# A change to a kernel

A Trainium2 kernel in raw Bass. Each change is traced through the code before it is run; then its result is given, and at the end why.

## The inputs

From the reference program:

~~~python
D_MODEL = 1024
BATCH = 1
SEQ = 256
DEPTH = 1
DEC_BATCH = 8
DEC_SEQ = 1
PAST_LEN = 2048
PAGE_SIZE = 128
MLA_HEADS = 8
Q_LORA = 256
KV_LORA = 128
QK_NOPE = 128
QK_ROPE = 64
V_HEAD = 128
ROPE_THETA = 10000.0
ATTN_SCALE = (QK_NOPE + QK_ROPE) ** -0.5
Q_BLOCK = 128
GLA_HEADS = 4
GLA_DK = 128
GLA_DV = 256
GLA_RANK = 16
GLA_TAU = 16.0
GLA_CHUNK = 64
N_MEM = 256
MEM_HEADS = 4
MEM_HEAD_DIM = 128
N_EXPERTS = 32
TOP_K = 4
D_FF = 1024
SWIGLU_LIMIT = 7.0
SWIGLU_ALPHA = 1.702
EPS = 1e-6
MLA_V_WIDTH = MLA_HEADS * V_HEAD
GLA_K_WIDTH = GLA_HEADS * GLA_DK
GLA_V_WIDTH = GLA_HEADS * GLA_DV
MEM_WIDTH = MEM_HEADS * MEM_HEAD_DIM
IN_SPLITS = (Q_LORA, KV_LORA, QK_ROPE, GLA_K_WIDTH, GLA_K_WIDTH, GLA_V_WIDTH, GLA_V_WIDTH, GLA_RANK, D_MODEL, D_MODEL)
D_IN = Q_LORA + KV_LORA + QK_ROPE + 2 * GLA_K_WIDTH + 2 * GLA_V_WIDTH + GLA_RANK + 2 * D_MODEL
kernel_name = "hybrid_mla_gla_moe_decode_step"
~~~

The reference program's inputs, by name, type and shape:

~~~text
x_prompt: float32 [1, 256, 1024]
x_sample: float32 [8, 1, 1024]
cache_kv_latent: float32 [1, 160, 128, 128]
cache_k_rope: float32 [1, 160, 128, 64]
state_gla: float32 [1, 8, 4, 128, 256]
cache_mem_k: float32 [1, 8, 256, 4, 128]
cache_mem_v: float32 [1, 8, 256, 4, 128]
page_table: int32 [8, 16]
mem_prompt: float32 [1, 256, 1024]
g_attn: float32 [1, 1024]
w_in: float32 [1, 1024, 5584]
g_q: float32 [1, 256]
g_kv: float32 [1, 128]
w_uq: float32 [1, 256, 1536]
w_uk: float32 [1, 128, 8, 128]
w_uv: float32 [1, 128, 8, 128]
w_a2: float32 [1, 16, 512]
b_a: float32 [1, 512]
g_gla: float32 [1, 256]
w_o_mla: float32 [1, 1024, 1024]
w_o_gla: float32 [1, 1024, 1024]
w_out: float32 [1, 1024, 1024]
g_mem: float32 [1, 1024]
w_mk: float32 [1, 1024, 512]
w_mv: float32 [1, 1024, 512]
g_cross: float32 [1, 1024]
w_mq: float32 [1, 1024, 512]
w_mo: float32 [1, 512, 1024]
g_ffn: float32 [1, 1024]
w_router: float32 [1, 1024, 32]
b_router: float32 [1, 32]
w_gate_up: float32 [1, 32, 1024, 2048]
b_gate_up: float32 [1, 32, 2048]
w_down: float32 [1, 32, 1024, 1024]
b_down: float32 [1, 32, 1024]
g_final: float32 [1024]
~~~

## The kernel

This version passes the check below. Parts that the changes do not touch are left out, as marked.

~~~python
from contextlib import ExitStack
import numpy as np
import concourse.bass as bass
from concourse import mybir
ALU = mybir.AluOpType
ACT = mybir.ActivationFunctionType
F32 = mybir.dt.float32
I32 = mybir.dt.int32
U32 = mybir.dt.uint32
AX = mybir.AxisListType.X
P = 128
D = 1024
KC = D // P
PROMPT, SAMPLE = 256, 8
T = PROMPT + SAMPLE
TILES = [(0, 128), (128, 128), (256, 8)]
H_MLA, NOPE, ROPE, LORA = 8, 128, 64, 128
H_GLA, DK, DV, CH = 4, 128, 256, 64
NCH = PROMPT // CH
H_MEM, NMEM = 4, 256
NE, TOPK, DFF = 32, 4, 1024
# ... lines 22 to 34 left out
GAINS = {"g_attn": 0, "g_mem": 8, "g_cross": 16, "g_ffn": 24, "g_final": 32, "g_q": 40, "g_kv": 42, "g_gla": 43, "b_a": 45}
# ... lines 36 to 45 left out
MOE_END = 13352
# ... lines 47 to 86 left out
LIN = (["cq0", "cq1", "ckv", "kr", "rotk", "mk0"]
       + [f"qn{h}" for h in range(8)] + [f"qr{j}" for j in range(4)] + [f"rot{j}" for j in range(4)]
       + [f"ql{h}" for h in range(8)] + ["mk1", "qb", "own0", "own1", "rep0", "rep1", "mk2", "mk3", "mv0", "mv1"]
       + ["ga"] + EARLY[0:2] + [f"la{h}" for h in range(4)]
       + [n for h in range(8) for n in EARLY[2 + 2 * h:4 + 2 * h] + AT_UNIT.get(h, []) + [f"att{h}"]]
       + ["uv7", "gg0", "A0", "A1", "gg1", "gg2"] + [f"kv{n}" for n in range(4)] + ["gg3"] + [f"kv{n}" for n in range(4, 8)]
# ... lines 93 to 99 stand in the diff
BY_CHUNK = ()
TURN = (["gains0", "gains1", "uk0", "uk1"] + [f"m{c}" for c in range(8)]
# ... lines 102 to 108 stand in the diff
        ("uv", "uv7"), ("gg0", "gg3"), ("gg1", "gg7"), ("zm0", "zm3"), ("zm1", "zm7"), ("zg0", "zg3"), ("zg1", "zg7"),
        ("om0", "om3"), ("om1", "om7"), ("og0", "og3"), ("og1", "og7"), ("wo0", "wo3"), ("wo1", "wo7"), ("mq", "mq3"), ("mo", "mo7")]
RI = {n: i for i, (n, _) in enumerate(RING)}
# ... lines 112 to 120 left out
def build(nc, ins, outs, consts, gains):
    (x_prompt, x_sample, cache_lat, cache_rope, state_gla, mem_k_in, mem_v_in, page_table, mem_prompt, w_in,
# ... lines 123 to 126 left out
    with ctx:
        sems = {}
        def S(name):
            if name not in sems:
                sems[name] = ctx.enter_context(nc.semaphore("s_" + name))
            return sems[name]
# ... lines 133 to 142 left out
        A = sb("arena", ARENA)
# ... lines 144 to 149 left out
        ident, ones = con("ident"), con("ones")
# ... lines 151 to 155 left out
        def view(o, n, b=None):
            v = A[:, o:o + n]
            return v if b is None else v.rearrange("p (a b) -> p a b", b=b)
        X = ring[:, 4 * SLOT:6 * SLOT]
        def xview(o, n, b=None):
            v = X[:, o:o + n]
            return v if b is None else v.rearrange("p (a b) -> p a b", b=b)
# ... lines 163 to 170 left out
        big2, big3, big4, big5 = (view(4160 + 2112 * i, 2112, T) for i in range(4))
# ... lines 172 to 204 left out
        def lin_bank(name):
            return B[LI[name] % 4]
# ... lines 207 to 210 left out
        def turned(eng, name):
            eng.wait_ge(turn_sem(name), TI[name] // 2 + 1)
        def lin_done(eng, name):
            eng.wait_ge(S("product_out"), LI[name] + 1)
        def lin_full(eng, name):
            eng.wait_ge(S("product_full"), LI[name] + 1)
        def normed_done(eng, k):
            order = list(NORM_CHUNKS)
            eng.wait_ge(S("normed"), sum(NORM_CHUNKS[j] for j in order[:order.index(k) + 1]))
# ... lines 220 to 255 left out
        AT = xview(3072, 512).rearrange("p (c h t) -> p c h t", c=2, h=H_GLA)
# ... lines 257 to 268 left out
        o_tok = view(12608, 2048, D)
        silu_gg = big5
        gla_out = big4
# ... lines 272 to 284 stand in the diff
        def moe_buf(n, b=None):
            v = view(mo_[0], n, b)
            mo_[0] += n
# ... lines 288 to 299 left out
        eyes = moe_buf(36)
# ... lines 301 to 319 left out
        def hn_part(i):
            tt, g = ROWS[i]
            n = TILES[tt][1]
            src = row_bank(i)[0:n, :].rearrange("t (p k) -> t k p", k=KC)
# ... lines 324 to 327 left out
        def _(sp):
# ... lines 329 to 342 left out
            for n, (name, _) in enumerate(RING):
# ... lines 344 to 347 left out
                src, nk, cols = trunk[name]
                if name == "in_a":
                    dst = into(RING_SLOT[n], nk, cols)
                    sp.dma_start(dst[:, 0:KC // 2, :], src[:, 0:KC // 2, :]).then_inc(S("in_a_first_half"), 16)
                    sp.dma_start(dst[:, KC // 2:KC, :], src[:, KC // 2:KC, :]).then_inc(S(f"slot{RING_SLOT[n]}_loaded"), 16)
                else:
                    sp.dma_start(into(RING_SLOT[n], nk, cols), src).then_inc(S(f"slot{RING_SLOT[n]}_loaded"), 16)
# ... lines 355 to 358 left out
            def load_expert(n, rows, used=None):
                if used is not None:
                    sp.wait_ge(S(f"slot{n}_used"), used)
                sp.dma_start(slot(n).rearrange("p (c n) -> p c n", n=rows.shape[-1]), rows).then_inc(S(f"slot{n}_loaded"), 16)
# ... lines 363 to 414 left out
            last_reader = {RING_SLOT[n]: reader for n, (_, reader) in enumerate(RING)}
            lin_full(sp, last_reader[3])
            load_expert(3, gate_up_of(0, 0))
            lin_full(sp, last_reader[1])
            load_expert(1, gate_up_of(0, 1))
            lin_full(sp, last_reader[2])
            load_expert(2, gate_up_of(0, 2))
# ... lines 422 to 428 stand in the diff
            sp.wait_ge(S("stored"), 16 * 7)
            load_expert(7, gate_up_of(1, 3))
            lin_full(sp, last_reader[0])
            load_expert(0, gate_up_of(1, 2))
            lin_full(sp, "lg")
# ... lines 434 to 457 left out
        def _(pool):
# ... lines 459 to 479 left out
            pool.wait_ge(S("turn_full"), TI["m7"] + 1)
            for n in range(16):
                if n >= 4:
                    pool.wait_ge(S("keys_turned"), n - 3)
# ... lines 484 to 492 left out
            for n in range(16):
                if n < 4:
                    pool.wait_ge(S("keys_turned"), n + 13)
# ... lines 496 to 543 left out
            load_state(7)
            for b in range(5, 8):
                store_state(b)
            pool.wait_ge(S("state_p_out"), 16)
# ... lines 548 to 561 stand in the diff
                pool.dma_start(b_gu[32 * j:32 * j + 32, :], b_gate_up[0, :, 512 * j:512 * j + 512]).then_inc(S("biases"), 16)
            pool.wait_ge(S("stored"), 16 * 7)
            for i in range(NST):
                state_out(pool, i)
        @block.tensor
        def _(pe):
            order = [0, 0]
            def open_bank(name):
                assert LIN[order[0]] == name, name
                order[0] += 1
                if LI[name] >= 4:
                    pe.wait_ge(S("product_out"), LI[name] - 3)
            def lin(name, parts, width, m=P):
                open_bank(name)
                for j, (l, r) in enumerate(parts):
                    mm = nc.tensor.matmul(lin_bank(name)[0:m, 0:width], l, r, start=(j == 0), stop=(j == len(parts) - 1))
                mm.then_inc(S("product_full"), 1)
            def turn(name, parts):
                assert TURN[order[1]] == name, name
                order[1] += 1
                i = TI[name]
                if i >= 2:
                    pe.wait_ge(turn_sem(name), i // 2)
                for at, src in parts:
                    k, m = src.shape[0], src.shape[-1]
                    r = src.base_partition()
                    mm = nc.tensor.transpose(turn_bank(name)[0:m, at:at + k], src, ident[r:r + k, r:r + k])
                mm.then_inc(S("turn_full"), 1)
            def turn_last_rows(name, columns):
                assert TURN[order[1]] == name, name
                order[1] += 1
                pe.wait_ge(turn_sem(name), TI[name] // 2)
# ... lines 594 to 610 left out
            def project(names, ring_name, nk, cols, rhs, width=T, m=P, first=0):
                w_ready(pe, ring_name)
                for j, name in enumerate(names):
# ... lines 614 to 618 left out
                    mm.then_inc(S("product_full"), 1)
# ... lines 620 to 637 left out
            def input_half(name, a, m, half):
# ... lines 639 to 647 left out
                if half == 1:
                    mm.then_inc(S("product_full"), 1)
# ... lines 650 to 725 left out
            def past_scores(g):
                pe.wait_ge(S("keys_turned"), 8 * g + 8)
                for c in range(6):
                    for j in range(4):
                        for a in range(4):
                            rows = slice(32 * a, 32 * a + 32)
# ... lines 732 to 735 left out
            def early(*numbers):
                for n in numbers:
                    if n < len(EARLY):
                        group, at = [("gv0", 0), ("gq", 4), ("gk", 8), ("gv1", 12)][n // 4]
# ... lines 740 to 754 left out
            for k in range(KC):
                rows = slice(32 * (k % 4), 32 * (k % 4) + 32)
# ... lines 757 to 810 left out
                nc.tensor.matmul(out[:, P:2 * P], ckv_tok[:, 1, :], t[:, 2, :], start=False, stop=True).then_inc(S("product_full"), 1)
            def past_values(i):
# ... lines 813 to 822 left out
                mm.then_inc(S("product_full"), 1)
# ... lines 824 to 855 left out
            def chunk_scores(tt):
# ... lines 857 to 863 left out
                mm.then_inc(S("product_full"), 1)
# ... lines 865 to 870 left out
            def chunk_products(h):
                for odd in range(2):
                    open_bank(f"kv{2 * h + odd}")
                for tt in range(2):
                    for odd in range(2):
                        rows = slice(CH * odd, CH * odd + CH)
                        mm = nc.tensor.matmul(lin_bank(f"kv{2 * h + odd}")[:, DV * tt:DV * tt + DV], ko_tok[rows, tt, 128 * h:128 * h + 128],
                                              v_tok[rows, tt, DV * h:DV * h + DV], start=True, stop=True)
                        if tt == 1:
                            mm.then_inc(S("product_full"), 1)
# ... lines 881 to 900 left out
            for n in range(4):
                tt, pair = n // 2, n % 2
                open_bank(f"go{n}")
                for h in (2 * pair, 2 * pair + 1):
                    at = DV * (h % 2)
                    for odd in range(2):
                        rows = slice(CH * odd, CH * odd + CH)
                        nc.tensor.matmul(lin_bank(f"go{n}")[rows, at:at + DV], AT[rows, tt, h, :], v_tok[rows, tt, DV * h:DV * h + DV],
                                         start=(at == 0), stop=(tt + odd == 0 and at > 0))
            for n in range(4):
                tt, pair = n // 2, n % 2
                for h in (2 * pair, 2 * pair + 1):
                    at = DV * (h % 2)
                    for c in (2 * tt, 2 * tt + 1):
                        rows = slice(CH * (c % 2), CH * (c % 2) + CH)
# ... lines 916 to 918 left out
                mm.then_inc(S("product_full"), 1)
# ... lines 920 to 930 left out
            for c in range(KC):
                project([f"zg{c}"], f"zg{c // 4}", 8, 512, n_T, first=128 * (c % 4))
                step_after(f"zg{c}")
                if c == 4:
                    pe.wait_ge(S("o_sample"), 1)
                    open_bank("spick")
                    for j in range(2):
                        mm = nc.tensor.matmul(lin_bank("spick")[:, 32 * j:32 * j + 32], o_smp[:, 128 * j:128 * j + 128],
                                              ident.rearrange("p (h k) -> p h k", k=32)[:, :, 0:8], start=True, stop=True)
                    mm.then_inc(S("product_full"), 1)
            for half in range(2):
                project([f"om{c}" for c in range(4 * half, 4 * half + 4)], f"om{half}", 8, 512, big3)
            turned(pe, "gt2")
            turned(pe, "gt3")
            pe.wait_ge(S("gla_gated"), 4)
            for half in range(2):
                project([f"og{c}" for c in range(4 * half, 4 * half + 4)], f"og{half}", 8, 512, gla_out)
# ... lines 948 to 956 stand in the diff
                for k in range(KC):
                    if h == 0:
                        pe.wait_ge(S("gained"), k + 1)
                    mm = nc.tensor.matmul(lin_bank(f"mq{h}")[:, 0:T], w("mq", 8, 512)[:, k, P * h:P * h + P], late_T[:, k, :],
                                          start=(k == 0), stop=(k == KC - 1))
                mm.then_inc(S("product_full"), 1)
                if h == 0:
                    norm(5, row_squares[0], 1, T)
            def memory_scores(h):
                if h >= 2:
                    pe.wait_ge(S("x_exped"), h - 1)
                for qb in range(2):
                    mm = nc.tensor.matmul(SCORE_BANKS[h % 2][:, NMEM * qb:NMEM * qb + NMEM], qx[:, h, P * qb:P * qb + P], memk[:, h, :],
                                          start=True, stop=True)
                mm.then_inc(S("x_scores"), 1)
            def probs_turned(h):
                pe.wait_ge(S("x_probs"), h + 1)
                turn(f"xp{h}", [(PROMPT * j + P * qb, xatt[h % 2][:, qb, P * j:P * j + P]) for j in range(2) for qb in range(2)])
# ... lines 975 to 1036 stand in the diff
            def turn_row_tile(i):
                tt, g = ROWS[i]
                t0, n = TILES[tt]
                if i >= 3:
                    pe.wait_ge(S("rows_copied"), i - 2)
                for j in range(4):
                    mm = nc.tensor.transpose(row_bank(i)[0:n, 128 * j:128 * j + 128], late_T[:, 4 * g + j, t0:t0 + n], ident)
                mm.then_inc(S("rows_turned"), 1)
            open_bank("lg")
            for k in range(KC):
                pe.wait_ge(S("gained"), KC + k + 1)
                mm = nc.tensor.matmul(lin_bank("lg")[NE * (k % 4):NE * (k % 4) + NE, 0:T], w_r[:, NE * k:NE * k + NE], late_T[:, k, :], start=(k < 4), stop=(k >= 4))
            mm.then_inc(S("product_full"), 1)
            pe.wait_ge(S("squares"), squares_before(6) + 1)
            for tt, (t0, n) in enumerate(TILES):
                mm = nc.tensor.matmul(B[4][0:n, tt:tt + 1], row_squares[0][:, t0:t0 + n], ones[:, 0:1], start=True, stop=True)
# ... lines 1053 to 1065 left out
            nc.tensor.matmul(ranks[:, 0:2 * NE], con("before"), take_wide[:, NE:3 * NE], start=False, stop=False)
            nc.tensor.matmul(ranks[:, 2 * NE:3 * NE], ones, take[:, 0, :], start=False, stop=True).then_inc(S("product_full"), 1)
# ... lines 1068 to 1264 left out
        def _(act):
            order = [0]
            steps = [0]
            def link(ins):
                steps[0] += 1
                ins.then_inc(S("act_step"), 1)
                act.wait_ge(S("act_step"), steps[0])
            def out(name, dst, func=ACT.Copy, m=P, width=T, src=None, **kw):
                assert LIN[order[0]] == name, name
                order[0] += 1
                lin_full(act, name)
                nc.scalar.activation(dst, lin_bank(name)[0:m, 0:width] if src is None else src, func, **kw).then_inc(S("product_out"), 1)
# ... lines 1277 to 1279 left out
            def turn_out(name, parts):
                assert TI[name] % 2 == 1, name
                act.wait_ge(S("turn_full"), TI[name] + 1)
                for dst, m, (a, b) in parts:
                    ins = nc.scalar.copy(dst, turn_bank(name)[0:m, a:b])
                ins.then_inc(S("turned_by_act"), 1)
# ... lines 1286 to 1340 left out
            def past_exp(g):
                act.wait_ge(S("past_bias"), g + 1)
                nc.scalar.activation(past_own[:, g:g + 1], past_max[:, g, 1:2], ACT.Exp, bias=past_bias[:, g:g + 1], scale=ATTN_SCALE)
                nc.scalar.activation(past[:, g, :], past[:, g, :], ACT.Exp, bias=past_bias[:, g:g + 1], scale=ATTN_SCALE,
                                     accum_out=past_sum[:, g:g + 1]).then_inc(S("past_exp"), 1)
# ... lines 1346 to 1375 left out
            def decay_step(u):
# ... lines 1377 to 1391 left out
                if u == 9:
                    nc.scalar.activation(gb[:, :, 0:PROMPT], gb[:, :, 0:PROMPT], ACT.Exp, scale=-1.0 / 16).then_inc(S("k_factors"), 1)
# ... lines 1394 to 1397 left out
            def unit_exp(h):
                act.wait_ge(S("shifted"), h + 1)
                for qb, cols in QUERY_BLOCKS:
                    u = 2 * h + qb
                    ins = nc.scalar.activation(att[h % 2][:, cols], att[h % 2][:, cols], ACT.Exp, bias=nmx[:, u:u + 1],
                                               accum_out=nmx[:, 16 + u:17 + u])
# ... lines 1404 to 1433 left out
            def outer_products(b):
# ... lines 1435 to 1438 left out
                for half in range(2):
                    if b:
                        act.wait_ge(S("state_half"), 2 * b - 1 + half)
                    for h in (2 * half, 2 * half + 1):
                        ins = nc.scalar.activation(outer[half][:, DV * (h % 2):DV * (h % 2) + DV], v_wide[b % 4][:, DV * h:DV * h + DV], ACT.Copy,
                                                   scale=gkT[:, h, PROMPT + b:PROMPT + b + 1])
# ... lines 1445 to 1469 left out
            for n in range(4):
                tt, pair = n // 2, n % 2
                lin_full(act, f"go{n}")
                for j in range(2):
                    i = 2 * n + j
                    nc.scalar.activation(gla_out[:, i, 0:PROMPT], lin_bank(f"go{n}")[:, DV * j:DV * j + DV], ACT.Square,
                                         accum_out=gla_sum[:, i:i + 1]).then_inc(S("gla_squared"), 1)
# ... lines 1477 to 1482 left out
            for c in range(KC):
# ... lines 1484 to 1486 left out
                if c == 3:
                    for h in range(H_GLA):
                        if TI[f"gt{h}"] % 2:
                            act.wait_ge(S("turn_full"), TI[f"gt{h}"] + 1)
                            for j in range(2):
                                ins = nc.scalar.activation(gla_out[:, 2 * h + j, 0:PROMPT], turn_bank(f"gt{h}")[:, DV * j:DV * j + DV], ACT.Copy,
                                                           scale=gT[:, GAINS["g_gla"] + j:GAINS["g_gla"] + j + 1])
# ... lines 1494 to 1498 left out
            for c in range(KC):
# ... lines 1500 to 1502 left out
                if c == 2:
                    act.wait_ge(S("state_read"), 8)
                    nc.scalar.activation(o_smp_junk, SCORE_BANK[:, 0:DV], ACT.Square, accum_out=gla_sum[:, 8:9]).then_inc(S("o_sample_squared"), 1)
                    act.wait_ge(S("gla_inverse"), 2)
                    link(nc.scalar.activation(gla_scale[:, 8:9], gla_scale[:, 8:9], ACT.Sqrt))
                    nc.scalar.activation(o_smp, SCORE_BANK[:, 0:DV], ACT.Copy, scale=gla_scale[:, 8:9]).then_inc(S("o_sample"), 1)
                if c == 4:
                    out("spick", gla_out.rearrange("p (h j) t -> p j h t", j=2)[:, :, :, PROMPT:T],
                        src=lin_bank("spick")[:, 0:64].rearrange("p (j h b) -> p j h b", j=2, h=H_GLA))
# ... lines 1512 to 1514 left out
            for c in range(KC):
                out(f"og{c}", big2[:, c, :])
            state_out(act, 1)
            for c in range(KC):
# ... lines 1519 to 1531 stand in the diff
                    ins = nc.scalar.activation(xatt[h % 2][:, qb, :], SCORE_BANKS[h % 2][:, NMEM * qb:NMEM * qb + NMEM], ACT.Exp,
                                               bias=xshift[:, 2 * h + qb:2 * h + qb + 1], accum_out=xsum[:, 2 * h + qb:2 * h + qb + 1])
                ins.then_inc(S("x_exped"), 1)
            def probs_out(h):
                if TI[f"xp{h}"] % 2:
                    turn_out(f"xp{h}", [(xattT[h % 2].rearrange("p a b -> p (a b)"), P, (0, 512))])
            def memory_out(h):
                out(f"xh{h}", xo[:, h, 0:PROMPT], width=PROMPT)
# ... lines 1540 to 1561 stand in the diff
                act.wait_ge(S("rows_turned"), i + 1)
                dst, src = hn_part(i)
                tt = ROWS[i][0]
                nc.scalar.activation(dst, src, ACT.Copy, scale=rstd_tok[0:TILES[tt][1], tt:tt + 1]).then_inc(S("rows_copied"), 1)
# ... lines 1566 to 1578 left out
            nc.scalar.activation(weights, weights, ACT.Exp).then_inc(S("top_exp"), 1)
            order[0] += 1
            def seats_out(half, first, last, bank=None):
                bank = B[2 + 3 * half] if bank is None else bank
                nc.scalar.copy(xg[:, 4 * half + first:4 * half + last, :].rearrange("p k (e c) -> p k e c", e=2)[:, :, :, 0:SEATS],
                               bank[:].rearrange("p (k e c) -> p k e c", k=4, e=2)[:, first:last, :, 0:SEATS]).then_inc(S("x_pair"), 1)
# ... lines 1585 to 1603 left out
            def hidden_out(n):
                act.wait_ge(S("hidden_turned"), n + 1)
                nc.scalar.copy(hT.rearrange("p a b -> p (a b)"), B[3][:]).then_inc(S("hT"), 1)
            def sigmoid(n):
                act.wait_ge(S("gate"), n + 1)
                nc.scalar.activation(sg, gate, ACT.Sigmoid, scale=1.702).then_inc(S("sigmoid"), 1)
# ... lines 1610 to 1617 left out
            def expert_pair(q, p, first, last=False):
# ... lines 1619 to 1630 left out
                nc.scalar.copy(wselT, B[6][:, 0:T]).then_inc(S("weights_copied"), 1)
# ... lines 1632 to 1651 left out
            def squares_of_rows(tt, g):
                i, n = 2 * tt + g, TILES[tt][1]
                act.wait_ge(S("sum_rows"), i + 1)
                nc.scalar.activation(y_junk[0:n, i, :], Y_BANK[tt][g][0:n, :], ACT.Square, scale=float(D ** -0.5),
                                     accum_out=y_mean[0:n, i:i + 1]).then_inc(S("sum_squared"), 1)
# ... lines 1657 to 1670 left out
            nc.scalar.activation(y_tok[0:SAMPLE, 2, 0:512], y_tok[0:SAMPLE, 2, 0:512], ACT.Copy, scale=y_mean[0:SAMPLE, 8:9]).then_inc(S("rstd"), 1)
            assert order[0] == len(LIN)
        @block.vector
        def _(dve):
            V = nc.vector
            steps = [0]
            def link(ins):
                steps[0] += 1
                ins.then_inc(S("dve_step"), 1)
                dve.wait_ge(S("dve_step"), steps[0])
            def turn_out(name, parts):
                assert TI[name] % 2 == 0, name
                dve.wait_ge(S("turn_full"), TI[name] + 1)
                for dst, m, (a, b) in parts:
                    ins = V.tensor_copy(dst, turn_bank(name)[0:m, a:b])
                ins.then_inc(S("turned_by_dve"), 1)
            def square(src, dst):
                V.tensor_tensor(dst, src, src, ALU.mult).then_inc(S("squares"), 1)
# ... lines 1689 to 1709 left out
            def flat(v):
                return v.rearrange("p a b -> p (a b)")
            def bc(v, shape):
                return v.to_broadcast(shape)
# ... lines 1714 to 1736 left out
                V.tensor_tensor(dst, lin_bank(name)[:, 0:T], rstd2[:, 0, :], ALU.mult).then_inc(S("product_out"), 1)
# ... lines 1738 to 1861 left out
            def recurrence_step(u):
# ... lines 1863 to 1865 left out
                if u in (4, 5):
                    for h in (2 * u - 8, 2 * u - 7):
                        V.tensor_tensor_scan(gb[:, h, 0:PROMPT], con("carry"), gla[:, h, 0:PROMPT], 0.0, ALU.mult, ALU.add).then_inc(S("cumulated"), 1)
                if u in (6, 7):
                    dve.wait_ge(S("cumulated"), 4)
                    for h in (2 * u - 12, 2 * u - 11):
                        bh = gb[:, h, 0:PROMPT].rearrange("p (c t) -> p c t", c=NCH)
                        V.tensor_tensor(gtmp[:, h, 0:PROMPT].rearrange("p (c t) -> p c t", c=NCH), bc(bh[:, :, CH - 1:CH], [P, NCH, CH]), bh,
                                        ALU.subtract).then_inc(S("to_chunk_end"), 1)
# ... lines 1875 to 1931 left out
            V.tensor_tensor(AT3, AT3, bc(con("upto")[:, None, :], [P, 8, CH]), ALU.mult).then_inc(S("gla_scores"), 1)
# ... lines 1933 to 1952 left out
            for h in range(H_GLA):
                if TI[f"gt{h}"] % 2 == 0:
                    dve.wait_ge(S("turn_full"), TI[f"gt{h}"] + 1)
# ... lines 1956 to 1960 left out
                else:
                    turned(dve, f"gt{h}")
# ... lines 1963 to 1967 left out
            inverse_of_mean(slice(8, 9))
            lin_done(dve, "spick")
            for j in range(2):
                smp = gla_out.rearrange("p (h j) t -> p j h t", j=2)[:, j, :, PROMPT:T]
                gate_smp = silu_gg.rearrange("p (h j) t -> p j h t", j=2)[:, j, :, PROMPT:T]
                V.scalar_tensor_tensor(out=smp, in0=smp, scalar=gT[:, GAINS["g_gla"] + j:GAINS["g_gla"] + j + 1], in1=gate_smp,
# ... lines 1974 to 1979 stand in the diff
                lin_done(dve, f"og{c}")
                link(V.tensor_tensor(big2[:, c, :], big2[:, c, :], sig_zg[:, c, :], ALU.mult))
                V.tensor_tensor(mla_out[:, c, :], mla_out[:, c, :], big2[:, c, :], ALU.add).then_inc(S("merged"), 1)
            residuals = [0]
            def add_to_residual(parts_of, between=None):
                for c in range(KC):
                    residuals[0] += 1
                    V.tensor_tensor(h_T[:, c, :], h_T[:, c, :], parts_of(c), ALU.add).then_inc(S("resid_added"), 1)
                    dve.wait_ge(S("resid_added"), residuals[0])
                    total, part = row_squares
                    link(V.tensor_tensor(part if c else total, h_T[:, c, :], h_T[:, c, :], ALU.mult))
                    if c:
                        ins = V.tensor_tensor(total, total, part, ALU.add)
                        if c < KC - 1:
                            link(ins)
                        else:
                            ins.then_inc(S("squares"), 1)
                    if between is not None:
                        between(c)
            def evacuated(name, src):
                def part(c):
                    lin_done(dve, f"{name}{c}")
                    return src[:, c, :]
# ... lines 2003 to 2030 stand in the diff
                ins.then_inc(S("x_probs"), 1)
# ... lines 2032 to 2064 stand in the diff
            V.tensor_copy(rstd2[:, 0, :], lin_bank("lg")[:, 0:T]).then_inc(S("product_out"), 1)
            dve.wait_ge(S("square_sums"), 5)
            V.tensor_scalar(rstd_tok[:, 0:2], B[4][:, 0:2], 1.0 / D, EPS, ALU.mult, ALU.add)
            link(V.tensor_scalar(rstd_tok[0:SAMPLE, 2:3], B[4][0:SAMPLE, 2:3], 1.0 / D, EPS, ALU.mult, ALU.add))
            V.reciprocal(rstd_tok[:, 0:2], rstd_tok[:, 0:2])
            V.reciprocal(rstd_tok[0:SAMPLE, 2:3], rstd_tok[0:SAMPLE, 2:3]).then_inc(S("inverse"), 1)
            dve.wait_ge(S("rstd"), 6)
            for tt, (_, n) in enumerate(TILES):
                lin_full(dve, f"lt{tt}")
                V.scalar_tensor_tensor(out=logits[0:n, tt, PADS:], in0=lin_bank(f"lt{tt}")[0:n, 0:NE], scalar=rstd_tok[0:n, tt:tt + 1], in1=b_r[0:n, :],
                                       op0=ALU.mult, op1=ALU.add).then_inc(S("product_out"), 1)
# ... lines 2076 to 2084 left out
            V.tensor_tensor(weights, logits[:, :, PADS:], bc(top8[:, :, 0:1], [P, 3, NE]), ALU.subtract).then_inc(S("top_shifted"), 1)
            by_place = [P, 3, 2, CAP]
            def one_hots(ranks):
                V.tensor_tensor(sel.rearrange("p t (e c) -> p t e c", e=2), bc(con("count")[:, None, None, 0:CAP], by_place),
                                bc(ranks[:, :, :, None], by_place), ALU.is_equal).then_inc(S("selected"), 1)
            def weigh(columns):
                V.tensor_tensor(wsel.rearrange("p t (e c) -> p t e c", e=2), sel.rearrange("p t (e c) -> p t e c", e=2),
                                bc(columns[:, :, :, None], by_place), ALU.mult).then_inc(S("weighted"), 1)
            def pick_bias(eye):
                V.tensor_copy(pick_b, bc(eye.rearrange("p (e o) -> p e o", o=1), [P, 2, CAP])).then_inc(S("bias_picked"), 1)
# ... lines 2095 to 2099 left out
            V.tensor_copy(cnts[:, 0:NE], lin_bank("rk")[:, 2 * NE:3 * NE]).then_inc(S("product_out"), 1)
# ... lines 2101 to 2106 left out
            V.tensor_tensor(cw[:, :, 0:NE], weights, bc(top_sum[:, 3:6, None], [P, 3, NE]), ALU.mult).then_inc(S("routed"), 1)
# ... lines 2108 to 2117 left out
            def add_scattered(m, first, last):
                for c in range(first, last):
                    dve.wait_ge(S("scattered"), 8 * m + c + 1)
                    V.tensor_tensor(h_T[:, c, :], h_T[:, c, :], B[5 + c % 3][:, 0:T], ALU.add).then_inc(S("added"), 1)
            def hidden(n, p, q, odd):
# ... lines 2123 to 2127 left out
                V.scalar_tensor_tensor(out=up, in0=up, scalar=1.0, in1=gate, op0=ALU.add, op1=ALU.mult).then_inc(S("gated_up"), 1)
# ... lines 2129 to 2131 left out
            def expert_pair(q, p, first, last=False):
# ... lines 2133 to 2138 left out
                V.tensor_copy(cureye, eyes[:, bass.ds(2 * q, 4)]).then_inc(S("pair_columns"), 1)
# ... lines 2140 to 2160 left out
            with dve.If(npass > 1):
                with dve.Fori(1, npass) as p:
                    V.tensor_scalar(posm, posm, float(-SEATS), None, ALU.add).then_inc(S("next_ranks"), 1)
# ... lines 2164 to 2168 left out
            def inverse_of_rows(tt, n):
# ... lines 2170 to 2173 left out
                V.reciprocal(m, m).then_inc(S("inverse"), 1)
# ... lines 2175 to 2195 left out
def kernel(**inputs):
# ... lines 2197 to 2199 left out
    arrays, ins = {}, []
# ... lines 2201 to 2204 left out
    rows = np.concatenate([np.ascontiguousarray(inputs[name]).reshape(-1, P) for name in GAINS])
# ... lines 2206 to 2214 left out
~~~

## The check

Each version is built for the chip and then run in the instruction-level simulator with its race detector on. The run must end, and the outputs must be finite and agree with the reference within bounds. A version can fail by a data race, a semaphore race, a deadlock, NaN or inf, wrong values, a read of memory that it has not written, or a refusal by the build. The simulator fills memory that was never written with NaN and refuses most reads of bytes that still belong to an earlier tile.

## Change 1, to the kernel above

~~~diff
--- before.py
+++ after.py
@@ -93,7 +93,7 @@
        + ["gg4", "gg5"] + [f"go{n}" for n in range(4)] + ["gg6", "gg7"]
        + [f"zm{c}" for c in range(8)] + [f"zg{c}" for c in range(5)] + ["spick"] + [f"zg{c}" for c in range(5, 8)]
        + [f"om{c}" for c in range(8)] + [f"og{c}" for c in range(8)] + [f"wo{c}" for c in range(8)]
-       + [f"mq{h}" for h in range(4)] + ["xs", "xh0", "xh1", "xpv0", "xpv1", "xh2", "xpick", "xh3"]
+       + [f"mq{h}" for h in range(4)] + ["xq", "xs", "xh0", "xh1", "xpv", "xpick", "xh2", "xh3"]
        + [f"mo{c}" for c in range(8)] + ["lg", "lt0", "lt1", "lt2", "rk"])
 LI = {n: i for i, n in enumerate(LIN)}
 NORM_CHUNKS = {3: 2, 4: 1, 1: 1}
@@ -102,7 +102,7 @@
         + ["ckvt", "krt"] + [f"P0_{c}" for c in range(4)] + ["mkt0", "mkt1"]
         + [n for h in range(8) for n in [f"pt{h}"] + TURN_AT_UNIT.get(h, [])]
         + ["ko0", "ko1"] + [f"gt{h}" for h in range(4)]
-        + [f"xk{b}_{g}" for b in range(8) for g in range(2)] + ["xp0", "xp1", "xst", "xp2", "xp3"]
+        + ["xp0", "xp1", "xm", "xp2", "xp3"]
         + ["cwt"])
 TI = {n: i for i, n in enumerate(TURN)}
 RING = [("in_a", "kr"), ("uq", "qr3"), ("mk", "mk3"), ("mv", "mv1"), ("gv0", "gv3"), ("gq", "gq3"), ("gk", "gk3"), ("gv1", "gv7"),
@@ -272,13 +272,24 @@
         mla_out, sig_zm, sig_zg = view(2048, 2112, T), xview(0, 2112, T), xview(2112, 2112, T)
         qx, xo = view(4160, 1056, T), view(4160 + 1056, 1056, T)
         Kx = view(MOE_END, 8192).rearrange("p (b t n) -> p b t n", b=8, t=2)
-        KxT = [view(MOE_END - 1024 + 1024 * b, 1024, NMEM) for b in range(8)]
-        Vx = [xview(1024 * b, 1024, 512) for b in range(8)]
-        xq_wide = view(8384, 1024)
-        xov = [view(9408 + 512 * i, 512) for i in range(2)]
+        KxB = [view(MOE_END - 1024 + 1024 * b, 1024) for b in range(8)]
+        Vx = [xview(4096 * g, 4096, 512) for g in range(2)]
+        xq_wide = view(8384, 1040)[:, 16:1040]
+        xov = view(9424, 512)
         xatt = [view(6272 + 512 * i, 512, NMEM) for i in range(2)]
         xattT = [view(7296 + 512 * i, 512, PROMPT) for i in range(2)]
-        xs, xsT = view(2048, 256), view(2304, 256, P)
+        xs_all, xs_own, xs_exp, xs_turned = view(2048, 256), view(2304, 64), view(2368, 64), view(2432, 64)
+        xs_stat, head_of_row = view(2496, 2), view(10464, 4)
+        row_stat, row_max, row_part = view(2624, 256), view(2880, 32), view(2912, 128)
+        row_total, row_weight, weighed_pick = view(3040, 32), view(3072, 128), view(3200, 32)
+        xs_wide = view(9936, 528)[:, 16:528]
+        def wide_queries(a):
+            return xq_wide[32 * a:32 * a + 32, :].rearrange("p (c b n) -> p c b n", c=4, b=8)[:, :, :, 4 * a:4 * a + 4]
+        def turned_queries(a):
+            return lin_bank("xq")[32 * a:32 * a + 32, 0:128].rearrange("p (c h b) -> p c b h", c=4, h=H_MEM)
+        def window(wide, k, c, g):
+            at = c * 256 + 32 * k - 16 * g
+            return bass.AP(wide.tensor, wide.offset + at, [list(wide.ap[0]), [1, 32]])
         xshift, xsum, xinv = (view(2560 + 16 * i, 10) for i in range(3))
         hn_tok = view(4160, 3072, D)
         mo_ = [7232]
@@ -422,7 +433,7 @@
             lin_full(sp, "xs")
             load_expert(6, gate_up_of(0, 3))
             load_expert(DOWN_SLOT[0], down_of(0, 0))
-            lin_full(sp, "xpv1")
+            lin_full(sp, "xpv")
             load_expert(4, gate_up_of(1, 0))
             load_expert(5, gate_up_of(1, 1))
             lin_done(sp, "xh3")
@@ -548,14 +559,16 @@
             lin_full(pool, "og0")
             for b in range(8):
                 pool.dma_start(Kx[:, b], mem_k_in[0, b].rearrange("(t p) h d -> p t (h d)", p=P)).then_inc(S(f"memory{b}"), 16)
-            def memory_values(first, last):
-                for b in range(first, last):
-                    pool.wait_ge(S(f"memory{b}"), 16)
-                    pool.dma_start(Vx[b], mem_v_in[0, b].rearrange("(t p) h d -> p t (h d)", p=P)).then_inc(S(f"memory{b}"), 16)
+            def memory_values(g, first, last):
+                for j in range(4):
+                    pool.wait_ge(S(f"memory{4 * g + j}"), 16)
+                    pool.dma_start(Vx[g][32 * j:32 * j + 32, first:last, :],
+                                   mem_v_in[0, 4 * g + j].rearrange("(s k) h d -> k s (h d)", k=32)[:, first:last, :]).then_inc(S(f"memory{4 * g + j}"), 16)
             state_out(pool, 2)
-            memory_values(5, 8)
+            memory_values(1, 1, 8)
             pool.wait_ge(S("merged"), KC)
-            memory_values(0, 5)
+            memory_values(0, 0, 8)
+            memory_values(1, 0, 1)
             pool.wait_ge(S("y_rows"), 4)
             pool.dma_start(y_rows[0:32, :], b_down[0]).then_inc(S("biases"), 16)
             for j in range(4):
@@ -948,9 +961,6 @@
             pe.wait_ge(S("merged"), 8)
             for c in range(KC):
                 project([f"wo{c}"], f"wo{c // 4}", 8, 512, mla_out, first=128 * (c % 4))
-                pe.wait_ge(S(f"memory{c}"), 16)
-                for g in range(2):
-                    turn(f"xk{c}_{g}", [(NMEM * i + P * t, Kx[:, c, t, P * (2 * g + i):P * (2 * g + i) + P]) for i in range(2) for t in range(2)])
             w_ready(pe, "mq")
             for h in range(4):
                 open_bank(f"mq{h}")
@@ -975,62 +985,73 @@
             def memory_values(h):
                 turned(pe, f"xp{h}")
                 lin(f"xh{h}", [(memv[:, j, P * h:P * h + P], xattT[h % 2][:, j, :]) for j in range(2)], PROMPT)
+            def sample_queries():
+                open_bank("xq")
+                for c in range(4):
+                    for a in range(4):
+                        mm = nc.tensor.matmul(lin_bank("xq")[32 * a:32 * a + 32, 32 * c:32 * c + 32], ident[:, 32 * c:32 * c + 32],
+                                              qx[:, :, PROMPT:T], start=True, stop=True)
+                mm.then_inc(S("product_full"), 1)
             def sample_scores():
-                pe.wait_ge(S("x_wide"), 3)
-                turned(pe, "xk7_0")
-                turned(pe, "xk7_1")
+                pe.wait_ge(S("x_wide"), 2)
+                lin_done(pe, "xq")
                 open_bank("xs")
                 for g in range(2):
-                    for h in range(H_MEM):
+                    for c in range(4):
                         for j in range(4):
-                            a = 32 * (16 * g + 4 * j + h)
-                            mm = nc.tensor.matmul(lin_bank("xs")[32 * j:32 * j + 32, 0:NMEM], xq_wide[:, a:a + 32], KxT[4 * g + j][:, h, :],
-                                                  start=(g + h == 0), stop=(g + h == 4))
+                            b = 4 * g + j
+                            mm = nc.tensor.matmul(lin_bank("xs")[32 * j:32 * j + 32, 0:NMEM].rearrange("p (x k) -> p x k", k=32), window(xq_wide, b, c, g),
+                                                  KxB[b].rearrange("p (x c k) -> p x c k", c=4, k=32)[:, :, c, :], start=(g + c == 0), stop=(g + c == 4))
                 mm.then_inc(S("product_full"), 1)
-            def sample_values(g):
-                open_bank(f"xpv{g}")
+            def sample_values():
+                pe.wait_ge(S("x_sample"), 2)
+                for b in range(8):
+                    pe.wait_ge(S(f"memory{b}"), 32 + 16 * (b // 4))
+                open_bank("xpv")
                 for t in range(2):
-                    for j in range(4):
-                        if t == 0:
-                            pe.wait_ge(S(f"memory{4 * g + j}"), 32)
-                        mm = nc.tensor.matmul(lin_bank(f"xpv{g}")[32 * j:32 * j + 32, :], xsT[:, t, 32 * j:32 * j + 32],
-                                              Vx[4 * g + j][:, t, :], start=(t == 0), stop=(t == 1))
+                    for g in range(2):
+                        for a in range(4):
+                            mm = nc.tensor.matmul(lin_bank("xpv")[32 * a:32 * a + 32, :], window(xs_wide, 8 * t + 4 * g + a, 0, g),
+                                                  Vx[g][:, 4 * t + a, :], start=(t + g == 0), stop=(t + g == 2))
+                mm.then_inc(S("product_full"), 1)
+            def sample_weights():
+                pe.wait_ge(S("x_sample"), 4)
+                open_bank("xpick")
+                nc.tensor.matmul(lin_bank("xpick")[:, 64:65], row_weight[0:1, :], ones[0:1, 0:1], start=True, stop=True).then_inc(S("x_weights"), 1)
+            def sample_rows():
+                pe.wait_ge(S("x_sample"), 5)
+                lin_done(pe, "xpv")
+                for h in range(H_MEM):
+                    mm = nc.tensor.matmul(lin_bank("xpick")[:, 8 * h:8 * h + 8], xov[:, P * h:P * h + P], weighed_pick[:, h:32:4], start=True, stop=True)
                 mm.then_inc(S("product_full"), 1)
             lin_done(pe, "mq1")
             memory_scores(0)
+            lin_done(pe, "mq3")
+            sample_queries()
             memory_scores(1)
-            lin_done(pe, "mq3")
             sample_scores()
             probs_turned(0)
             probs_turned(1)
             memory_scores(2)
             memory_scores(3)
             memory_values(0)
-            lin_done(pe, "xs")
-            turn("xst", [(P * t, xs[:, P * t:P * t + P]) for t in range(2)])
+            pe.wait_ge(S("x_exped"), 3)
+            turn("xm", [(P * i, xs_stat[:, i:i + 1]) for i in range(2)])
             memory_values(1)
-            turned(pe, "xst")
-            sample_values(0)
-            sample_values(1)
+            sample_values()
+            sample_weights()
             probs_turned(2)
             probs_turned(3)
+            sample_rows()
             memory_values(2)
-            lin_done(pe, "xpv1")
-            open_bank("xpick")
-            for g in range(2):
-                for h in range(4):
-                    mm = nc.tensor.matmul(lin_bank("xpick")[:, 16 * g:16 * g + 16].rearrange("p (j h) -> p h j", h=4)[:, h, :],
-                                          xov[g][:, 128 * h:128 * h + 128], ident.rearrange("p (j k) -> p k j", k=32)[:, 4 * g + h, :],
-                                          start=True, stop=True)
-            mm.then_inc(S("product_full"), 1)
             memory_values(3)
             lin_done(pe, "xpick")
             w_ready(pe, "mo")
             for c in range(KC):
                 open_bank(f"mo{c}")
                 for k in range(4):
-                    if c == 0 and k == 3:
-                        lin_done(pe, "xh3")
+                    if c == 0 and k >= 2:
+                        lin_done(pe, f"xh{k}")
                     mm = nc.tensor.matmul(lin_bank(f"mo{c}")[:, 0:T], w("mo", 4, 1024)[:, k, 128 * c:128 * c + 128], xo[:, k, :],
                                           start=(k == 0), stop=(k == 3))
                 mm.then_inc(S("product_full"), 1)
@@ -1519,13 +1540,16 @@
                 out(f"wo{c}", big2[:, c, :])
                 if c:
                     gain(c - 1, 0, "g_cross")
-                for g in range(2):
-                    if TI[f"xk{c}_{g}"] % 2:
-                        turn_out(f"xk{c}_{g}", [(KxT[c].rearrange("p a b -> p (a b)")[:, 512 * g:512 * g + 512], P, (0, 512))])
             gain(KC - 1, 0, "g_cross")
             root(5, rstd2)
             assert LIN[order[0]:order[0] + 4] == [f"mq{h}" for h in range(4)]
             order[0] += 4
+            lin_full(act, "xq")
+            act.wait_ge(S("x_wide"), 1)
+            for a in (2, 3):
+                ins = nc.scalar.copy(wide_queries(a), turned_queries(a))
+            ins.then_inc(S("product_out"), 1)
+            order[0] += 2
             def memory_exp(h):
                 act.wait_ge(S("x_shifted"), h + 1)
                 for qb in range(2):
@@ -1540,22 +1564,21 @@
             memory_exp(0)
             memory_exp(1)
             act.wait_ge(S("x_sample"), 1)
-            out("xs", xs, ACT.Exp, width=NMEM, bias=xshift[:, 8:9], accum_out=xsum[:, 8:9])
+            nc.scalar.activation(xs_exp, xs_own, ACT.Exp, bias=xshift[:, 8:9], accum_out=xs_stat[:, 1:2]).then_inc(S("x_exped"), 1)
             probs_out(0)
             probs_out(1)
             memory_exp(2)
-            if TI["xst"] % 2:
-                turn_out("xst", [(xsT.rearrange("p a b -> p (a b)"), P, (0, 256))])
             memory_exp(3)
+            lin_done(act, "xs")
             memory_out(0)
+            act.wait_ge(S("x_sample"), 3)
+            nc.scalar.activation(row_part[0:1, :], row_part[0:1, :], ACT.Exp).then_inc(S("x_exped"), 1)
             memory_out(1)
-            act.wait_ge(S("x_sample"), 2)
-            for g in range(2):
-                out(f"xpv{g}", xov[g], width=512, scale=xinv[:, 8:9])
+            out("xpv", xov, width=512)
             probs_out(2)
             probs_out(3)
+            out("xpick", xo[:, :, PROMPT:T], src=lin_bank("xpick")[:, 0:32].rearrange("p (h b) -> p h b", h=4))
             memory_out(2)
-            out("xpick", xo[:, :, PROMPT:T], src=lin_bank("xpick")[:, 0:32].rearrange("p (b h) -> p h b", b=8))
             memory_out(3)
             nc.scalar.activation(root_table, ident[:, 0:1], ACT.Sqrt)
             def row_tile_out(i):
@@ -1974,6 +1997,8 @@
                                        op0=ALU.mult, op1=ALU.mult).then_inc(S("gla_gated"), 1)
             dve.wait_ge(S("gla_gated"), 4)
             V.memset(y_rows, 0.0).then_inc(S("y_rows"), 4)
+            link(V.memset(eyes, 0.0))
+            V.tensor_reduce(eyes[:, 0:NE], ident.rearrange("p (j e) -> p e j", j=4), AX, ALU.add)
             lin_done(dve, "om7")
             link(V.tensor_tensor(mla_out, mla_out, sig_zm, ALU.mult))
             for c in range(KC):
@@ -2003,28 +2028,26 @@
                 return part
             dve.wait_ge(S("state_p_out"), 16)
             state_out(dve, 0)
-            def keys_turned(c):
-                for g in range(2):
-                    if TI[f"xk{c}_{g}"] % 2 == 0:
-                        turn_out(f"xk{c}_{g}", [(flat(KxT[c])[:, 512 * g:512 * g + 512], P, (0, 512))])
-            add_to_residual(evacuated("wo", big2), keys_turned)
-            V.memset(xq_wide, 0.0).then_inc(S("x_wide"), 1)
+            def turn_memory_keys(b):
+                if b < 8:
+                    dve.wait_ge(S(f"memory{b}"), 16)
+                    V.transpose(KxB[b], Kx[:, b].rearrange("p t n -> p (t n)"))
+            turn_memory_keys(0)
+            V.tensor_reduce(head_of_row, ident.rearrange("p (q h) -> p h q", h=H_MEM), AX, ALU.add)
+            V.memset(view(9936, 528), 0.0)
+            add_to_residual(evacuated("wo", big2), lambda c: turn_memory_keys(c + 1))
+            V.memset(view(8384, 1040), 0.0).then_inc(S("x_wide"), 1)
             inverse_of_squares(5, D, rstd2[:, 0, :])
             for h in range(4):
                 lin_full(dve, f"mq{h}")
                 V.scalar_tensor_tensor(out=qx[:, h, :], in0=lin_bank(f"mq{h}")[:, 0:T], scalar=MEM_SCALE, in1=rstd2[:, 0, :],
                                        op0=ALU.mult, op1=ALU.mult).then_inc(S("product_out"), 1)
-            dve.wait_ge(S("x_wide"), 1)
-            lin_done(dve, "mq3")
-            for g in range(2):
-                wide = xq_wide[:, 512 * g:512 * g + 512].rearrange("p (j x) -> p j x", j=4)[:, :, 4 * g:4 * g + 100:33]
-                V.tensor_copy(wide, qx[:, :, PROMPT + 4 * g:PROMPT + 4 * g + 4].rearrange("p h j -> p j h")).then_inc(S("x_wide"), 1)
             def memory_shift(h):
                 dve.wait_ge(S("x_scores"), h + 1)
                 V.tensor_reduce(xshift[:, 2 * h:2 * h + 2], SCORE_BANKS[h % 2][:].rearrange("p (a b) -> p a b", a=2), AX, ALU.max, negate=True)\
                     .then_inc(S("x_shifted"), 1)
             def memory_probs(h):
-                dve.wait_ge(S("x_exped"), h + 1)
+                dve.wait_ge(S("x_exped"), h + 1 + h // 2)
                 link(V.reciprocal(xinv[:, 2 * h:2 * h + 2], xsum[:, 2 * h:2 * h + 2]))
                 for qb in range(2):
                     ins = V.tensor_scalar(xatt[h % 2][:, qb, :], xatt[h % 2][:, qb, :], xinv[:, 2 * h + qb:2 * h + qb + 1], None, ALU.mult)
@@ -2032,33 +2055,75 @@
             def memory_turned(h):
                 if TI[f"xp{h}"] % 2 == 0:
                     turn_out(f"xp{h}", [(flat(xattT[h % 2]), P, (0, 512))])
+            def sample_queries():
+                dve.wait_ge(S("x_wide"), 1)
+                lin_full(dve, "xq")
+                for a in (0, 1):
+                    ins = V.tensor_copy(wide_queries(a), turned_queries(a))
+                ins.then_inc(S("x_wide"), 1)
+            def sample_scores():
+                lin_full(dve, "xs")
+                lin_done(dve, "xq")
+                of_heads = [P, 2, H_MEM, 32]
+                link(V.tensor_tensor(xs_all.rearrange("p (t h k) -> p t h k", t=2, h=H_MEM), lin_bank("xs")[:, 0:NMEM].rearrange("p (t h k) -> p t h k", t=2, h=H_MEM),
+                                     bc(head_of_row[:, None, :, None], of_heads), ALU.mult))
+                link(V.tensor_reduce(xs_own.rearrange("p (t k) -> p t k", t=2), xs_all.rearrange("p (t h k) -> p t k h", t=2, h=H_MEM), AX, ALU.add))
+                V.tensor_reduce(xshift[:, 8:9], xs_own, AX, ALU.max, negate=True).then_inc(S("x_sample"), 1)
+                dve.wait_ge(S("x_sample"), 1)
+                V.tensor_scalar(xs_stat[:, 0:1], xshift[:, 8:9], -1.0, None, ALU.mult).then_inc(S("product_out"), 1)
+            def sample_probs():
+                dve.wait_ge(S("x_exped"), 3)
+                link(V.transpose(xs_turned, xs_exp))
+                for j in range(4):
+                    rows = slice(32 * j, 32 * j + 32)
+                    ins = V.tensor_copy(xs_wide[rows, :].rearrange("p (k n) -> p k n", n=32)[:, :, 4 * j:4 * j + 4],
+                                        xs_turned[rows, :].rearrange("p (k h) -> p k h", h=H_MEM))
+                ins.then_inc(S("x_sample"), 1)
+            by_head = [1, 8, 4, H_MEM]
+            def row_shift():
+                turn_out("xm", [(row_stat[0:1, :], 1, (0, 256))])
+                turned(dve, "xm")
+                link(V.tensor_reduce(row_max[0:1, :].rearrange("p (x h) -> p x h", h=H_MEM), row_stat[0:1, 0:P].rearrange("p (x a h) -> p x h a", a=4, h=H_MEM), AX, ALU.max))
+                V.tensor_tensor(row_part[0:1, :].rearrange("p (x a h) -> p x a h", a=4, h=H_MEM), row_stat[0:1, 0:P].rearrange("p (x a h) -> p x a h", a=4, h=H_MEM),
+                                bc(row_max[0:1, :].rearrange("p (x o h) -> p x o h", o=1, h=H_MEM), by_head), ALU.subtract).then_inc(S("x_sample"), 1)
+            def row_weights():
+                dve.wait_ge(S("x_exped"), 6)
+                link(V.tensor_tensor(row_stat[0:1, 0:P], row_part[0:1, :], row_stat[0:1, P:2 * P], ALU.mult))
+                link(V.tensor_reduce(row_total[0:1, :].rearrange("p (x h) -> p x h", h=H_MEM), row_stat[0:1, 0:P].rearrange("p (x a h) -> p x h a", a=4, h=H_MEM), AX, ALU.add))
+                link(V.reciprocal(row_total[0:1, :], row_total[0:1, :]))
+                for g in range(2):
+                    ins = V.tensor_tensor(row_weight[0:1, :].rearrange("p (a g j h) -> p g j a h", a=4, g=2, j=4)[:, g],
+                                          row_part[0:1, :].rearrange("p (j g a h) -> p g j a h", j=4, g=2, a=4)[:, g],
+                                          bc(row_total[0:1, :].rearrange("p (j g o h) -> p g j o h", j=4, g=2, o=1)[:, g], [1, 4, 4, H_MEM]), ALU.mult)
+                ins.then_inc(S("x_sample"), 1)
+            def pick_weights():
+                dve.wait_ge(S("x_weights"), 1)
+                V.tensor_tensor(weighed_pick, eyes[:, 0:32], bc(lin_bank("xpick")[:, 64:65], [P, 32]), ALU.mult).then_inc(S("x_sample"), 1)
             memory_shift(0)
+            sample_queries()
             memory_shift(1)
             memory_probs(0)
             memory_probs(1)
-            lin_full(dve, "xs")
-            V.tensor_reduce(xshift[:, 8:9], lin_bank("xs")[:, 0:NMEM], AX, ALU.max, negate=True).then_inc(S("x_sample"), 1)
+            sample_scores()
             memory_turned(0)
             memory_turned(1)
+            sample_probs()
             memory_shift(2)
             memory_shift(3)
-            lin_done(dve, "xs")
-            V.reciprocal(xinv[:, 8:9], xsum[:, 8:9]).then_inc(S("x_sample"), 1)
-            if TI["xst"] % 2 == 0:
-                turn_out("xst", [(flat(xsT), P, (0, 256))])
+            row_shift()
             memory_probs(2)
+            row_weights()
             memory_probs(3)
+            pick_weights()
             memory_turned(2)
             memory_turned(3)
             V.memset(posm, FAR)
             V.memset(cw, 0.0)
-            V.memset(eyes, 0.0)
             V.memset(take_wide, 0.0)
             V.memset(rstd_tok, 0.0)
             V.memset(top8, 0.0)
             V.memset(logits, LOW)
             link(V.memset(unpicked, LOW))
-            link(V.tensor_reduce(eyes[:, 0:NE], ident.rearrange("p (j e) -> p e j", j=4), AX, ALU.add))
             V.tensor_copy(posm[:, 2, 0:NE], con("seat").to_broadcast([P, NE]))
             add_to_residual(evacuated("mo", big4))
             lin_full(dve, "lg")
~~~

### Trace

1. The diff, in its order.
 - LIN: adds "xq" before "xs", one "xpv" for two, and puts "xpick" before "xh2".
 - TURN: drops sixteen "xk" names; "xst" becomes "xm".
 - Buffers: KxT becomes KxB, Vx becomes two blocks of 4096; guarded xq_wide and xs_wide, small statistics at 2048 to 3232, `window`.
 - SP: a wait on "xpv". Pool: values by 32-partition strips.
 - PE: key transposes removed from the wo loop; sample functions new; mo waits for xh2 and xh3.
 - ACT: half of the xq copies, an exp of xs_own, an exp of row_part, xpv, xpick.
 - DVE: eyes made early, V.transpose of keys, sample softmax in pieces.

2. Does the issue order match the lists? PE opens mq0..3, xq, xs, xh0, xh1, xpv, xpick, xh2, xh3, which is LIN. It turns xp0, xp1, xm, xp2, xp3, which is TURN. ACT skips four, then two (xq, xs), then `out`s xh0, xh1, xpv, xpick, xh2, xh3. The asserts hold.

3. `turn_out("xm")` on DVE asserts an even TI. Sixteen names leave, so parity is kept; xm has the parity of xp0. The visible names before xp0 count 12+8+8+2+4=34, plus TURN_AT_UNIT, whose content is left out. Nothing printed shows an odd count.

4. Are product_out counts met in order? mq3 by DVE, then xq by ACT after product_full, which PE gives after `lin_done(pe, "mq3")`. xs is by DVE after `lin_done(dve, "xq")`. ACT then has `lin_done(act, "xs")` before xh0. The rest are ACT. Bank reuse: xpv takes xq's bank; DVE's read of it is covered by PE's earlier `x_wide` 2. xpick takes xs's bank, released by the last DVE instruction of sample_scores.

5. xq is read by two engines at once. DVE takes a=0,1 (partitions 0 to 63), ACT a=2,3 (64 to 127). The Trainium skill's PSUM page says two engines collide only in one bank and one 32-partition quadrant, and different quadrants ran clean. No collision.

6. Key layout. A 32x32 block transpose puts K[128t+32a+k, h, 32c+d] at KxB[32a+d, (t,h), c, k]. sample_queries puts q[h, 32c+d, b] at rows 32a+d, column h*8+b of strip c; wide_queries writes block (c,b), columns 4a+h. Window for b=0, c=0, g=0 starts at 0; b=4, g=1 at 112; b=7, c=3 at 768+224-16=976, ending 1008. For g=1 the first 16 columns are the preceding block's zero half. Output row is 32j+16g+4a+h. start is at g=c=0 in each quadrant, stop at g=1, c=3. Shapes [32,8,32] agree. head_of_row is p%4, so the mask keeps the own head.

7. KxB[b] lies over Kx[b-1]. transpose(b) follows transpose(b-1) on DVE with linked waits of the residual loop between, so the earlier read is over. KxB[7] is written in the loop at c=6; PE waits for x_wide 2, a later DVE increment. Removed `turned(pe, "xk7")` is replaced by that.

8. Values: Vx[g][32j+k, s] is key 32s+k of batch 4g+j, and s=4t+a. xs_turned index is 8t+4g+a, matching the window's k; the copy puts it in columns 4j+h. Output row is 32a+16g+4j+h. For t=1, g=1, a=3: k=15, start 464, end 496 of 512. start at t=g=0, stop at t=g=1.

9. Semaphores memory{b}: g=0 gets 16+16=32, g=1 gets 16+16+16=48; PE waits 32+16*(b//4). Two DMAs of g=1 may be in flight together, but only the total is awaited, so no partial count is trusted. DVE's wait for 16 can only be met by Kx, since values follow 16.

10. Does the early strip write live bytes? Vx[1] s=1..7 is xview 4608 to 8192; sig_zg ends at 4224. s=0 (4096 to 4608) and Vx[0] come after merged = 8. Formerly only 5120 upward went early; what held 4608 to 5120 is in left-out lines.

11. x_exped: memory_exp 0,1 give 1,2; sample exp 3; memory_exp 2,3 give 4,5; row exp 6. DVE waits h+1+h//2 = 1,2,4,5, then 3 and 6. x_sample 1 to 5 are all DVE. Counts agree.

12. PE turns xs_stat after `x_exped` 3, yet column 0 is written after x_sample 1, so does ACT's exp order it? It does not. But the turn also waits for xp0's evacuation, and so does memory_values(0); with xm even, xp0 is evacuated by DVE in memory_turned(0), after that tensor_scalar. The skill says VectorE is strict FIFO and the next op starts only when the pipe is empty. Closed, by the bank wait rather than the named one.

13. Deadlock walk. DVE: shift 0, queries, shift 1, probs 0 and 1, scores, turned, sample_probs (exped 3), shifts 2 and 3, row_shift (xm, after PE memory_values(0)), probs 2, row_weights (exped 6: ACT after memory_out(0), x_sample 3), probs 3, pick_weights (PE sample_weights, needing x_sample 4). PE goes on to xp2, xp3 (x_probs 4), then sample_rows (x_sample 5, xpv by ACT after memory_out(1)). ACT's probs_out(2) follows xpv and precedes xpick. No cycle.

14. Row merge: row_stat index (x=(j,g), a, h); part = max minus common max, exp, total over a, weight stored as (a g j h), equal to xpv's row order. xpick takes columns h::4, that is b=4g+j, at 8h+b; ACT reads (h b). Matches xo. The one-column weight at 64 is read by DVE before the later matmuls, held by x_sample 5.

15. Addresses: statistics 2048 to 3232 lie in mla_out, which is dead after wo. xov ends at 9936, xs_wide with its guard runs 9936 to 10464, head_of_row ends 10468, inside big4, free after `lin_done(dve, "og7")`. mo's output over it starts after xpick. The old memset removed after the memory stage leaves eyes alone, but its address is in left-out lines: it must avoid KxB[0] (12328 to 13352) and big3, big4. y_rows is already written at that same point.

16. Engine legality: transpose, tensor_copy and reduce work on SBUF or one PSUM input; the multiply in pick_weights has one PSUM input. K=1 matmul uses partition 0 for both. SP overwrites slots 4 and 5 after xpv, their last reader.

17. Nothing printed fails. The riskiest new access is xm's read of xs_stat column 0, closed by xp0's DVE evacuation; the early eyes write stays unseen. A pass is forecast.

Verdict before the run: it passes the check (chance of passing: 72 in 100).

### Result

The version passed the check. It also gave the right result on a Trainium2 chip.

## Why change 1 passed

A near version failed with a data race:

~~~text
RaceCondition: Single-core race (core 0)
READ(arena) without proper synchronization with prior op WRITE(arena) which is DVE instruction #274, but this READ is only synchronized with DVE instructions through #272.
Prior Instruction I-5962 : DVE TensorReduce out=[dt.float32@arena_set+2500:[[25640, 128], [1, 4]]] in=[dt.float32@consts_sb_set:[[449, 128], [1, 4], [4, 32]]] op=AluOpType.add axis=AxisListType.X 
Current Instruction I-2666 :  PE Matmult out=[dt.float32@bank2_set:[[512, 128], [1, 264]]] in=[dt.float32@arena_set+2312:[[25640, 128], [1, 264]], dt.float32@ring_set+12800:[[24576, 128], [1, 128]]] start_tensor_calc=False stop_tensor_calc=False tile_size=(128, 128) tile_position=(0, 0) 
~~~

From that version to this one:

~~~diff
--- before.py
+++ after.py
@@ -280,8 +280,8 @@
         xattT = [view(7296 + 512 * i, 512, PROMPT) for i in range(2)]
         xs_all, xs_own, xs_exp, xs_turned = view(2048, 256), view(2304, 64), view(2368, 64), view(2432, 64)
-        xs_stat, head_of_row = view(2496, 2), view(2500, 4)
+        xs_stat, head_of_row = view(2496, 2), view(10464, 4)
         row_stat, row_max, row_part = view(2624, 256), view(2880, 32), view(2912, 128)
         row_total, row_weight, weighed_pick = view(3040, 32), view(3072, 128), view(3200, 32)
-        xs_wide = view(3232, 528)[:, 16:528]
+        xs_wide = view(9936, 528)[:, 16:528]
         def wide_queries(a):
             return xq_wide[32 * a:32 * a + 32, :].rearrange("p (c b n) -> p c b n", c=4, b=8)[:, :, :, 4 * a:4 * a + 4]
@@ -1051,6 +1051,6 @@
                 open_bank(f"mo{c}")
                 for k in range(4):
-                    if c == 0 and k == 3:
-                        lin_done(pe, "xh3")
+                    if c == 0 and k >= 2:
+                        lin_done(pe, f"xh{k}")
                     mm = nc.tensor.matmul(lin_bank(f"mo{c}")[:, 0:T], w("mo", 4, 1024)[:, k, 128 * c:128 * c + 128], xo[:, k, :],
                                           start=(k == 0), stop=(k == 3))
@@ -2035,5 +2035,5 @@
             turn_memory_keys(0)
             V.tensor_reduce(head_of_row, ident.rearrange("p (q h) -> p h q", h=H_MEM), AX, ALU.add)
-            V.memset(view(3232, 528), 0.0)
+            V.memset(view(9936, 528), 0.0)
             add_to_residual(evacuated("wo", big2), lambda c: turn_memory_keys(c + 1))
             V.memset(view(8384, 1040), 0.0).then_inc(S("x_wide"), 1)
~~~

The fragile place is where DVE prepares constants before the residual sum. `V.tensor_reduce(head_of_row, ...)` and the memset of `xs_wide` run before `add_to_residual(evacuated("wo", big2), ...)`, whose `lin_done` waits first show that a `wo` product has finished. At that point PE may still be reading `mla_out`, `view(2048, 2112, T)`, arena columns 2048 to 4160.

The passing code puts both outside it: `head_of_row` at 10464 to 10468 and the memset at 9936 to 10464. Both lie in `big4` (8384 to 10496), whose `og` readers finished before `lin_done(dve, "og7")`, passed earlier on DVE. The buffers that stay at 2048 to 3232 are written only after the `wo` and `mq` waits.

The near version had `view(2500, 4)`. The message names that write, DVE #274 at arena+2500, against a PE read at 2312 of 264 columns. That is chunk 1 of `mla_out`, 2312 to 2576, which contains 2500 to 2504. PE was ordered after DVE only through #272, and nothing held DVE back for PE. Its memset at 3232 to 3760 also lay in `mla_out`; the message does not name it. The deciding rule, that a write needs an order with the other engine's read, comes from the message; the addresses come from the code.

The trace in hindsight. The forecast was right. Step 15 decided it: it places `xs_wide` and `head_of_row` in `big4`, free after `lin_done(dve, "og7")`, and calls `mla_out` "dead after wo". Step 17 nevertheless ranks `xm` as riskiest.

Step 12 is false in "the next op starts only when the pipe is empty": the Vector page adds that an op that is not held starts earlier, and that the DRAIN is no data-visibility fence. The wait through `xp0`'s later DVE evacuation exists, and the checker accepted it.

Steps 3, 10 and 15 rested on left-out lines (`TURN_AT_UNIT`, the bytes at 4608 to 5120, the address of `eyes`). The simulator run raised no fault there, and the chip run gave the right result.

To carry over. When new scratch is laid over a buffer that another engine still reads, check each early constant write (a memset or reduce hoisted before the wait) against the last reader of those exact columns, not only the main writes that come later.
